# Re-sequencing of the projection, recurrence, attention and gate steps in the planner's issue order

A Trainium2 kernel in Tile, reviewed for correctness before it was run.

## The reference

~~~python
import math
import jax, jax.numpy as jnp
from jax import lax
import numpy as np
D_MODEL = 1024
BATCH = 1
SEQ = 1024
DEPTH = 1
CHUNK = 64
Q_BLOCK = 128
A_HEADS = 8
A_HEAD_DIM = 64
A_WIDTH = A_HEADS * A_HEAD_DIM
B_EXPAND = 128
B_WIDTH = D_MODEL // 2
B_HEADS = B_WIDTH // B_EXPAND
B_DK = B_EXPAND
B_DV = B_WIDTH // B_HEADS
FFN_HIDDEN = int(math.ceil((8 * D_MODEL / 3) / 256) * 256)
ALPHA = (2 * DEPTH) ** 0.25
BETA = (8 * DEPTH) ** -0.25
LN_EPS = 1e-5
RMS_EPS = 1e-6
IN_WIDTHS = [A_WIDTH, A_WIDTH, A_WIDTH, A_HEADS,
             B_WIDTH, B_WIDTH, B_WIDTH, B_WIDTH,
             D_MODEL, D_MODEL]
IN_TOTAL = int(sum(IN_WIDTHS))
IN_SPLITS = [int(s) for s in np.cumsum(IN_WIDTHS)[:-1]]
kernel_name = "fox_hgrn2_gated_hybrid_deepnorm"
def layer_norm(x, g, b):
    xf = x.astype(jnp.float32)
    mu = jnp.mean(xf, axis=-1, keepdims=True)
    var = jnp.mean(jnp.square(xf - mu), axis=-1, keepdims=True)
    y = (xf - mu) * lax.rsqrt(var + LN_EPS) * g.astype(jnp.float32) + b.astype(jnp.float32)
    return y.astype(x.dtype)
def fox_attention(q, k, v, log_f):
    B, S, H, dh = q.shape
    nb = S // Q_BLOCK
    F = jnp.cumsum(log_f, axis=1).transpose(0, 2, 1)
    kh = k.transpose(0, 2, 1, 3)
    vh = v.transpose(0, 2, 1, 3)
    qb = q.reshape(B, nb, Q_BLOCK, H, dh).transpose(1, 0, 3, 2, 4)
    fq = F.reshape(B, H, nb, Q_BLOCK).transpose(2, 0, 1, 3)
    starts = jnp.arange(nb, dtype=jnp.int32) * Q_BLOCK
    key_pos = jnp.arange(S, dtype=jnp.int32)
    scale = dh ** -0.5
    def one_block(args):
        q_i, fq_i, start = args
        s = jnp.einsum('bhqd,bhkd->bhqk', q_i, kh).astype(jnp.float32) * scale
        s = s + fq_i[..., None] - F[:, :, None, :]
        q_pos = start + jnp.arange(Q_BLOCK, dtype=jnp.int32)
        causal = key_pos[None, :] <= q_pos[:, None]
        p = jax.nn.softmax(jnp.where(causal, s, -jnp.inf), axis=-1)
        return jnp.einsum('bhqk,bhkd->bhqd', p.astype(vh.dtype), vh)
    o = lax.map(one_block, (qb, fq, starts))
    return o.transpose(1, 0, 3, 2, 4).reshape(B, S, H * dh)
def hgrn2_chunkwise(q, k, v, log_f):
    B, S, H, dk = q.shape
    dv = v.shape[-1]
    nc = S // CHUNK
    def to_chunks(t):
        return t.reshape(B, nc, CHUNK, H, t.shape[-1]).transpose(1, 0, 3, 2, 4)
    qc, kc, vc, gc = to_chunks(q), to_chunks(k), to_chunks(v), to_chunks(log_f)
    incl = jnp.tril(jnp.ones((CHUNK, CHUNK), dtype=bool))
    def step(state, inp):
        q_i, k_i, v_i, g_i = inp
        b = jnp.cumsum(g_i, axis=2)
        o_inter = jnp.einsum('bhtd,bhde->bhte', q_i * jnp.exp(b), state)
        diff = b[:, :, :, None, :] - b[:, :, None, :, :]
        decay = jnp.exp(jnp.where(incl[None, None, :, :, None], diff, -jnp.inf))
        attn = jnp.einsum('bhtd,bhtsd,bhsd->bhts', q_i, decay, k_i)
        o_intra = jnp.einsum('bhts,bhse->bhte', attn, v_i)
        b_last = b[:, :, -1:, :]
        k_dec = k_i * jnp.exp(b_last - b)
        new_state = (jnp.exp(b_last[:, :, 0, :])[..., None] * state
                     + jnp.einsum('bhsd,bhse->bhde', k_dec, v_i))
        return new_state, o_inter + o_intra
    s0 = jnp.zeros((B, H, dk, dv), jnp.float32)
    _, o = lax.scan(step, s0, (qc, kc, vc, gc))
    return o.transpose(1, 0, 3, 2, 4).reshape(B, S, H, dv)
def hybrid_mixer(x, w_in, b_f, lb, norm_g, w_pa, w_pb, w_o):
    B, S, _ = x.shape
    proj = x @ w_in
    q_a, k_a, v_a, f_a, q_b, f_b, i_b, g_b, gate_a, gate_b = jnp.split(proj, IN_SPLITS, axis=-1)
    log_fa = jax.nn.log_sigmoid(f_a.astype(jnp.float32) + b_f.astype(jnp.float32))
    shp_a = (B, S, A_HEADS, A_HEAD_DIM)
    y_a = fox_attention(q_a.reshape(shp_a), k_a.reshape(shp_a), v_a.reshape(shp_a), log_fa)
    lbh = lb.astype(jnp.float32).reshape(B_HEADS, B_DK)
    f = lbh + (1.0 - lbh) * jax.nn.sigmoid(f_b.astype(jnp.float32).reshape(B, S, B_HEADS, B_DK))
    qh = jax.nn.silu(q_b.astype(jnp.float32)).reshape(B, S, B_HEADS, B_DK)
    vh = i_b.astype(jnp.float32).reshape(B, S, B_HEADS, B_DV)
    o_b = hgrn2_chunkwise(qh, 1.0 - f, vh, jnp.log(f))
    o_b = o_b * lax.rsqrt(jnp.mean(jnp.square(o_b), axis=-1, keepdims=True) + RMS_EPS)
    o_b = o_b * norm_g.astype(jnp.float32)
    y_b = (o_b.reshape(B, S, B_WIDTH) * jax.nn.sigmoid(g_b.astype(jnp.float32))).astype(x.dtype)
    p_a = y_a @ w_pa
    p_b = y_b @ w_pb
    merged = jax.nn.sigmoid(gate_a) * p_a + jax.nn.sigmoid(gate_b) * p_b
    return merged @ w_o
def swiglu_ffn(x, w_ff_in, w_ff_out):
    h = x @ w_ff_in
    u, g = jnp.split(h, 2, axis=-1)
    return (jax.nn.silu(g) * u) @ w_ff_out
def setup_inputs(seed: int = 0) -> dict:
    key = jax.random.key(seed)
    ks = jax.random.split(key, 16)
    f32 = jnp.float32
    x = jax.random.normal(ks[0], (BATCH, SEQ, D_MODEL), f32)
    col_scale = np.ones((IN_TOTAL,), np.float32)
    col_scale[2 * A_WIDTH:3 * A_WIDTH] = BETA
    v_b_start = 3 * A_WIDTH + A_HEADS + 2 * B_WIDTH
    col_scale[v_b_start:v_b_start + B_WIDTH] = BETA
    w_in = jax.random.normal(ks[1], (DEPTH, D_MODEL, IN_TOTAL), f32) * (D_MODEL ** -0.5) * jnp.asarray(col_scale)
    b_fgate = jnp.linspace(1.0, 5.0, A_HEADS, dtype=f32)[None, :] + 0.1 * jax.random.normal(ks[2], (DEPTH, A_HEADS), f32)
    hgrn_lb_logits = 0.1 * jax.random.normal(ks[3], (DEPTH, B_WIDTH), f32)
    hgrn_norm_g = 1.0 + 0.02 * jax.random.normal(ks[4], (DEPTH, B_DV), f32)
    w_branch_a = jax.random.normal(ks[5], (DEPTH, A_WIDTH, D_MODEL), f32) * (A_WIDTH ** -0.5) * BETA
    w_branch_b = jax.random.normal(ks[6], (DEPTH, B_WIDTH, D_MODEL), f32) * (B_WIDTH ** -0.5) * BETA
    w_out = jax.random.normal(ks[7], (DEPTH, D_MODEL, D_MODEL), f32) * (D_MODEL ** -0.5) * BETA
    ln1_g = 1.0 + 0.02 * jax.random.normal(ks[8], (DEPTH, D_MODEL), f32)
    ln1_b = 0.02 * jax.random.normal(ks[9], (DEPTH, D_MODEL), f32)
    w_ff_in = jax.random.normal(ks[10], (DEPTH, D_MODEL, 2 * FFN_HIDDEN), f32) * (D_MODEL ** -0.5)
    w_ff_out = jax.random.normal(ks[11], (DEPTH, FFN_HIDDEN, D_MODEL), f32) * (FFN_HIDDEN ** -0.5) * BETA
    ln2_g = 1.0 + 0.02 * jax.random.normal(ks[12], (DEPTH, D_MODEL), f32)
    ln2_b = 0.02 * jax.random.normal(ks[13], (DEPTH, D_MODEL), f32)
    return {"x": x, "w_in": w_in, "b_fgate": b_fgate, "hgrn_lb_logits": hgrn_lb_logits,
            "hgrn_norm_g": hgrn_norm_g, "w_branch_a": w_branch_a, "w_branch_b": w_branch_b,
            "w_out": w_out, "ln1_g": ln1_g, "ln1_b": ln1_b, "w_ff_in": w_ff_in,
            "w_ff_out": w_ff_out, "ln2_g": ln2_g, "ln2_b": ln2_b}
def reference(x, w_in, b_fgate, hgrn_lb_logits, hgrn_norm_g, w_branch_a, w_branch_b,
              w_out, ln1_g, ln1_b, w_ff_in, w_ff_out, ln2_g, ln2_b):
    sm = jax.nn.softmax(hgrn_lb_logits.astype(jnp.float32), axis=0)
    lower_bounds = jnp.cumsum(sm, axis=0) - sm[0:1]
    for l in range(DEPTH):
        mix = hybrid_mixer(x, w_in[l], b_fgate[l], lower_bounds[l], hgrn_norm_g[l],
                           w_branch_a[l], w_branch_b[l], w_out[l])
        x = layer_norm(ALPHA * x + mix, ln1_g[l], ln1_b[l])
        ffn = swiglu_ffn(x, w_ff_in[l], w_ff_out[l])
        x = layer_norm(ALPHA * x + ffn, ln2_g[l], ln2_b[l])
    return x
_drawn_inputs = setup_inputs
def setup_inputs(seed=0):
    import zlib
    import numpy as np
    out = dict(_drawn_inputs(seed))
    spreads = {}
    factors = {'hgrn_norm_g': 8.0, 'ln1_g': 2.883, 'ln1_b': 2.735, 'ln2_g': 2.888, 'ln2_b': 2.747}
    for name, (base, spread) in spreads.items():
        noise = np.random.default_rng([zlib.crc32(name.encode()), seed]).standard_normal(out[name].shape)
        drawn = base * np.exp(spread * noise) if base else spread * noise
        out[name] = __import__('jax').numpy.asarray(drawn.astype(out[name].dtype))
    for name, factor in factors.items():
        out[name] = (out[name] * factor).astype(out[name].dtype)
    return out
~~~

## The kernel before

This version passed the check below.

Parts that the change does not touch are left out, as marked.

~~~python
from contextlib import ExitStack
import numpy as np
import concourse.bass as bass
from concourse import mybir
from concourse._compat import with_exitstack
F32 = mybir.dt.float32
F32R = mybir.dt.float32r
BF16 = mybir.dt.bfloat16
U16 = mybir.dt.uint16
AF = mybir.ActivationFunctionType
ALU = mybir.AluOpType
PSUM = bass.MemoryType.PSUM
DRAM = bass.MemoryType.DRAM
P = 128
S = 1024
D = 1024
KC = D // P
NT = S // P
HA, DH = 8, 64
HB = 4
NB = 512
FF = 2816
CHUNKS = [[(0, n)] if n <= NB else [(0, n - w), (n - w, w)] for n, w in
          ((128, 0), (256, 0), (384, 0), (512, 0), (640, 256), (768, 256), (896, 384), (1024, 512))]
MERGE = {"g": "s"}
SPREAD = {"s": 2, "pt": 2, "pv": 1, "g": 1, "h": 2}
LOOSE = ("ps_s", "gt", "ps_h")
FIRST = 8
WARM = 7
ROUNDS = 36
ORDER = ("b10 00", "b11 01", "b20 21", "r0", "b12 02", "q0", "r1", "b13 03", "q1", "b22 23", "r2", "q2", "q3", "e0", "e1", "r3",
         "e2", "e3", "e4", "e5", "e6", "e7", "a0", "g0", "a1", "g1", "a2", "g2", "a3", "g3", "a4", "g4", "a5", "g5", "a6", "g6", "a7", "g7")
MARGIN = 1.06
SLACK = 400.0
SWITCH = 300.0
RING = 3
ALPHA = 2.0 ** 0.25
LN_EPS = 1e-5
RMS_EPS = 1e-6
LEVELS = (64, 32, 16, 8, 4, 2, 1)
MASKS = 1 + 4 * 62 + 64
BIG = 1e30
class Queue:
    def __init__(self, plan, engine, name):
        self.plan, self.engine, self.name = plan, engine, name
    def __getattr__(self, method):
        return lambda *args, **kw: self.plan.add(self, method, args, kw)
def o_bytes(ap):
    return ap.partition_size() * ap.free_size() * 4
class Plan:
    LAT = {"PE": 197.0, "ACT": 131.0, "DVE": 128.0, "POOL": 66.0, "SP": 2400.0}
    OWN = {"PE": 0.0, "ACT": 0.0, "DVE": 127.0, "POOL": 60.0, "SP": 2400.0}
    SOFT, LANDS, RATE = 950.0, 1050.0, 190.0
    SETS = {AF.Exp: 0, AF.Ln: 0, AF.Sigmoid: 1, AF.Silu: 2}
    def __init__(self, tc):
        self.tc = tc
        self.calls, self.tiles, self.log, self.first = [], {}, {}, {}
        self.queues, self.rank = {}, []
        self.early = 0
        self.lands = []
        self.loose = set()
        self.behind = ()
    def queue(self, name, engine):
        q = self.queues[name] = Queue(self, engine, name)
        return q
    def tile(self, pool, shape, dt, tag, name, bufs):
        t = pool.tile(shape, dt, tag=tag, name=name, bufs=bufs)
        self.tiles[t.tensor.name] = [tag, bufs, 0, 0.0]
        return t
    @staticmethod
    def box(ap):
        t = ap.tensor
        dims = ap.ap
        if str(ap.space).endswith(bass.MemoryType.DRAM):
            lo = ap.offset
            return t.name, (0, 1, lo, lo + 1 + sum(s * (n - 1) for s, n in dims))
        if str(ap.space).endswith(bass.MemoryType.PSUM):
            return t.name, (0, P, 0, 1 << 30)
        step = max(dims[0][0], 1)
        p0, lo = divmod(ap.offset, step)
        return t.name, (p0, p0 + dims[0][1], lo, lo + 1 + sum(s * (n - 1) for s, n in dims[1:]))
    def add(self, q, method, args, kw):
        outs, ins = [], []
        flat = list(args) + [v for k, v in kw.items() if k != "accum_out"]
        for i, v in enumerate(flat):
            if isinstance(v, bass.AP):
                (outs if i == 0 else ins).append(v)
        if "accum_out" in kw:
            outs.append(kw["accum_out"])
        if method == "copy_predicated" or "accum_op" in kw:
            ins.append(outs[0])
        n = len(self.calls)
        self.rank.append(n - self.early)
        pred = set(self.behind)
        names = set()
        for writes, aps in ((False, ins), (True, outs)):
            for ap in aps:
                name, b = self.box(ap)
                bank = str(ap.space).endswith(bass.MemoryType.PSUM)
                names.add(name)
                seen = self.log.setdefault(name, [])
                keep = []
                for e in seen:
                    m, w, c = e
                    hit = c[0] < b[1] and b[0] < c[1] and c[2] < b[3] and b[2] < c[3]
                    if hit and m != n and (w or writes or bank and self.calls[m][0] is not q):
                        pred.add(m)
                    if not (writes and m != n and b[0] <= c[0] and c[1] <= b[1] and b[2] <= c[2] and c[3] <= b[3]):
                        keep.append(e)
                keep.append((n, writes, b))
                self.log[name] = keep
        fresh = sorted(x for x in names if x in self.tiles)
        for name in fresh:
            self.tiles[name][2] += 1
            self.first.setdefault(name, n)
        both = sum(str(v.space).endswith("SB") and v.free_size() > 128 for v in ins) > 1
        self.lands.append(self.LANDS + o_bytes(outs[0]) / self.RATE if q.name == "POOL" and method == "dma_start" else 0.0)
        self.calls.append((q, method, args, kw, pred, names, fresh, self.cost(q.name, method, outs, ins, kw), both))
    def cost(self, eng, method, outs, ins, kw):
        o = outs[0]
        n = o.free_size()
        psum = any(str(a.space).endswith(bass.MemoryType.PSUM) for a in ins)
        if eng == "PE":
            dt = ins[0].dtype
            if method == "transpose":
                return 109.0
            if dt == F32:
                return 2 * max(112.0, n / 1.2 + 2)
            return n / 2.4 + 13.4 if n > 128 else 111.0
        if eng == "ACT":
            d = n / 1.2 + (52 if psum else 94) + 95 * (o.partition_size() == DH)
            if "accum_out" in kw:
                d += 93
            return d + 93 * sum(isinstance(kw.get(x), bass.AP) for x in ("scale", "bias"))
        if eng == "DVE":
            scal = sum(1 for a in ins if a.free_size() == 1 and n > 1)
            two = method in ("tensor_scalar", "tensor_copy") and not psum
            if method == "reciprocal":
                return 90.0
            if method == "tensor_tensor_scan":
                return n * 2.1 + 69
            if method == "copy_predicated":
                return n * 1.3 + 69
            if method == "bn_stats":
                n = ins[0].free_size()
            return n * (0.5208 if two else 1.0417) + 69 + 61 * min(scal, 2)
        if eng == "POOL":
            if method == "dma_start":
                return self.SOFT
            if method == "tensor_tensor" and kw.get("op") == ALU.pow:
                return 500 + 260 * n
            if method == "tensor_scalar":
                return n * 0.833 + 244
            return n * 2.35
        near = ins[0] if str(o.space).endswith(bass.MemoryType.DRAM) else o
        rate = 235.0 if near.partition_size() == DH else 220.0 if ins[0].ap[0][0] == 0 else 350.0
        return float(o.nbytes()) / rate
    def kind(self, call):
        return next((self.SETS.get(x) for x in call[2] if isinstance(x, AF)), None)
    def schedule(self, slack, wait):
        calls = self.calls
        tiles = {k: list(v) for k, v in self.tiles.items()}
        users = [[] for _ in calls]
        left = []
        for i, c in enumerate(calls):
            left.append(len(c[4]))
            for m in c[4]:
                users[m].append(i)
        ready = [0.0] * len(calls)
        self.took, self.after, self.users = [0.0] * len(calls), [], users
        gave = {}
        avail = {q: [] for q in self.queues}
        free = {q: 600.0 for q in self.queues}
        dma_free = 0.0
        ring = [0.0] * RING
        under_way = [0.0] * 8
        fifo, slots = {}, {}
        for name, i in sorted(self.first.items(), key=lambda kv: (self.turn[kv[1]], kv[1])):
            tag, bufs = self.tiles[name][:2]
            fifo.setdefault(tag, []).append(name)
            slots.setdefault(tag, [(0.0, "")] * bufs)
        head = dict.fromkeys(fifo, 0)
        for tag in fifo:
            fifo[tag].reverse()
        held = set()
        table = None
        order = {q: [] for q in self.queues}
        for i, c in enumerate(calls):
            if not left[i]:
                avail[c[0].name].append(i)
        done = 0
        self.times = [0.0] * len(calls)
        while done < len(calls):
            best = None
            for q, av in avail.items():
                for i in av:
                    t = max(free[q], ready[i])
                    ok = True
                    need = {}
                    for name in calls[i][6]:
                        if name in held:
                            continue
                        tag = self.tiles[name][0]
                        k = need.get(tag, 0)
                        if tag not in LOOSE and name not in self.loose and (len(fifo[tag]) <= k or fifo[tag][-1 - k] != name):
                            ok = False
                            break
                        if len(slots[tag]) <= k:
                            ok = False
                            break
                        t = max(t, sorted(slots[tag])[k][0] + 60)
                        need[tag] = k + 1
                    if not ok:
                        continue
                    if self.lands[i]:
                        t = max(t, ring[-RING])
                    if q == "SP":
                        t = max(t, under_way[-8])
                    if q == "ACT":
                        kind = self.kind(calls[i])
                        if kind is not None and kind != table:
                            t += wait
                    if best is None or (t, self.rank[i]) < best[:2]:
                        best = (t, self.rank[i], i, q)
            if best is None:
                raise RuntimeError("no call can be placed")
            t, _, i, q = best
            c = calls[i]
            avail[q].remove(i)
            d = c[7] * (1 if q in ("PE", "SP") else MARGIN)
            if q == "DVE" and c[8]:
                d += 0.7 * min(d, max(0.0, free["POOL"] - t))
# ... lines 233 to 361 left out
def trunk(ctx: ExitStack, tc, a: dict, out: bass.AP):
# ... lines 363 to 366 left out
    cst = ctx.enter_context(tc.tile_pool(name="cst", bufs=1))
    root = ctx.enter_context(tc.tile_pool(name="root", bufs=1))
    ps = ctx.enter_context(tc.tile_pool(name="ps", bufs=1, space=PSUM))
    dram = ctx.enter_context(tc.tile_pool(name="dram", bufs=1, space=DRAM))
    BUFS = {"x": 5, "v": 1, "m": 1, "qk": 6, "kb": 4, "pf": 4, "hl": 2, "ph": 4, "tt": 4, "gt": 2,
            "wr0": 1, "wr1": 1, "wh0": 2, "wh1": 2, "wl0": 2, "wl1": 2}
    BANKS = dict(SPREAD)
    for t in MERGE:
        BANKS["s"] += BANKS[t]
    ALL = tuple(t for t, n in sorted(SPREAD.items()) for _ in range(n))
    def bank(tag, name):
        tag = MERGE.get(tag, tag)
        return plan.tile(ps, [P, NB], F32, "ps_" + tag, name, BANKS[tag])
    def take(tag, shape, name, dt=F32):
        return plan.tile(root, [P] + shape, dt, tag, name, BUFS[tag])
# ... lines 382 to 385 left out
    def small(shape, name, bufs=4, tag=None):
        return plan.tile(cst, shape, F32, "c_" + (tag or name), name, bufs)
    def keep(shape, name, dt=F32, tag=None):
        return plan.tile(cst, shape, dt, "k_" + (tag or name), name, 1)
    def const(name, shape, dt=F32, tag=None):
        t = plan.tile(cst, shape, dt, "k_" + (tag or name), name, 1)
# ... lines 392 to 465 left out
    xa = take("m", [KC, NB], "xa_r")
    b11 = block(0, 0, ("kb", "kb"), "b11")
    b21 = block(1, 0, ("pf", "pf"), "b21")
    ring = [0]
# ... lines 470 to 474 left out
    def v_mul(p, T, o, first, outer=False):
        more = {} if first else {"skip_group_check": True}
        A = vops[p]
        for t, c in ((t, c) for t in range(4) for c in range(4)) if not outer else ((t, c) for c in range(4) for t in range(4)):
            mm3(o[t], A[0][c][:, blk(t)], A[1][c][:, blk(t)], T[0][c], T[1][c], first and c == 0, c == 3, more)
    for k, b, A, p, o in ((0, b11, A11, "p1", vx), (1, b21, A12, "p2", vy)):
        T = stationary4("v" + p)
# ... lines 482 to 498 left out
        v_mul(p, T, o, True, p == "p1")
    b12 = block(0, 1, ("qk", "qk"), "b12")
    b22 = block(1, 1, ("qk", "qk"), "b22")
    load(b12)
    load(b22)
    box1 = take("x", [4, S], "box1")
    plan.loose.add(box1.tensor.name)
# ... lines 506 to 513 left out
    for t in range(4):
        act.copy(p1v[t], vx[t])
    T1, T2, T4, T3 = rows(b12), rows(b22), rows(b21), rows(b11)
    for dst, x, y in ((T1, T1, T3), (T2, T2, T1), (T4, T4, T2)):
        for c in range(4):
            dve.tensor_sub(dst[c], x[c], y[c])
    split4(A22, a22)
    def product(p, src, o, first):
        T = stationary4("v" + p)
# ... lines 523 to 529 left out
    nf_d = dram.tile([HA, S], F32, name="nf_d")
    def forget_gates():
        LO, NC = 32, KC + 4
# ... lines 533 to 539 left out
        f_d = dram.tile([HA, S], F32, name="f_d")
# ... lines 541 to 551 left out
        BH = NT * HA
# ... lines 553 to 569 left out
    def forget_sums(nf, fz):
        BH = NT * HA
# ... lines 572 to 608 left out
    for c in range(4):
        dve.tensor_sub(a22[c], f(A12[0][c]), a22[c])
        dve.tensor_add(a22[c], a22[c], f(A12[1][c]))
        split(vops["p3"][0][c], vops["p3"][1][c], a22[c])
    b22 = block(1, 1, ("hl", "hl"), "b22_2")
    load(b22)
    product("p3", rows(b22), vy, False)
    for t in range(4):
        dve.tensor_add(p1v[t], vx[t], p1v[t])
# ... lines 618 to 623 left out
    ya_d = dram.tile([4, 2, 2, DH, S], F32, name="ya_d")
    v_d = dram.tile([HA, P, NT, 2, DH], F32, name="v_d")
# ... lines 626 to 629 left out
    qk_d = dram.tile([4, 4, P, S], F32, name="qk_d")
# ... lines 631 to 642 left out
    b_d = dram.tile([3, HB, P, S], F32, name="b_d")
    def slot(box, i):
        return box[:, i, :].rearrange("p (c t) -> p c t", t=P)
    def mul(name, n, src, o, first):
        lane = lanes[0]
        lanes[0] ^= 1
        T = [take(f"w{x}{lane}", [4, P], f"T{name}{n}{x}", F32R) for x in "hl"]
# ... lines 650 to 655 left out
    def strassen_pair(name, srcs, raws, banks, perm, put):
        for src, t in zip(srcs, raws):
            sync.dma_start(t, src)
        b11, b12, b21, b22 = quarters(*raws)
        p1, p5 = (half("ph", f"{name}_{i}") for i in ("p1", "p5"))
        oa, ob = (bank(t, f"{name}_{t}") for t in banks)
        def pv(o):
            return o.rearrange("p (j c t) -> p c j t", c=2, t=P) if perm else o
        def sv(t):
            return t.rearrange("p (c j t) -> p c j t", c=2, t=P) if perm else t
        mul(name, "p1", b11, oa, True)
        act.copy(sv(p1), pv(oa))
        dve.tensor_sub(b12, b12, b11)
        mul(name, "p2", b21, ob, True)
        dve.tensor_add(sv(p1), pv(ob), sv(p1))
        put(0, 0, p1, sv)
        t2 = take("tt", [4, P], f"w{name}_t2")
        dve.tensor_sub(t2, b22, b12)
        mul(name, "p6", t2, oa, False)
        u2 = half("tt", f"{name}_u2")
        act.copy(sv(u2), pv(oa))
        mul(name, "p5", b12, ob, True)
        dve.tensor_sub(b11, t2, b11)
        mul(name, "p7", b11, oa, False)
        act.copy(sv(p5), pv(oa))
        dve.tensor_add(sv(p5), pv(ob), sv(p5))
# ... lines 682 to 684 left out
        put(0, 1, pv(oa), sv)
        mul(name, "p3", b22, ob, False)
        dve.tensor_add(sv(u2), pv(ob), sv(u2))
        put(1, 0, u2, sv)
# ... lines 689 to 724 left out
    gate_d = dram.tile([2, KC, P, S], F32, name="gate_d")
    part_d = dram.tile([KC, 2, P, NB], F32, name="part_d")
    def gate_early(n, u, tag):
        sync.dma_start(u, a["w_g"][divmod(2 * n + 1, KC)])
        b12, b22 = u[:, :4], u[:, 4:]
        dve.tensor_sub(b12, b22, b12)
        for k, (p, src) in enumerate((("p3", b22), ("p7", b12))):
            o = bank(tag, f"ge{n}_{k}")
            mul(f"ge{n}", p, src, o, True)
# ... lines 734 to 736 left out
    def gate_late(n, raws, banks):
        at = [divmod(2 * n + j, KC) for j in range(2)]
        name = f"gl{n}"
        for j in range(2):
            sync.dma_start(raws[j], a["w_g"][at[j]])
        b11, b12, b21, b22 = quarters(*raws)
        oa, ob = (bank(t, f"{name}_{t}") for t in banks)
        def store(j, hf, t):
            i, fb = at[j]
            sync.dma_start(gate_d[i, fb, :, hs(hf)], t)
        (p1, x), (p3, p7) = ((t[:, 0], t[:, 1]) for t in (take("qk", [2, NB], f"{name}_{i}") for i in "ab"))
        mul(name, "p1", b11, oa, True)
        act.copy(p1, oa)
        dve.tensor_sub(b12, b12, b11)
        mul(name, "p2", b21, ob, True)
        dve.tensor_add(p1, ob, p1)
        store(0, 0, p1)
        dve.tensor_sub(b22, b22, b12)
        mul(name, "p6", b22, oa, False)
        act.copy(x, oa)
        mul(name, "p5", b12, ob, True)
        dve.tensor_add(x, ob, x)
        for k, t in enumerate((p3, p7)):
# ... lines 760 to 763 left out
        store(1, 1, x)
        dve.tensor_sub(b21, b21, b22)
        mul(name, "p4", b21, oa, False)
        dve.tensor_add(p7, oa, p7)
        store(0, 1, p7)
    def qk_load(h):
        p, i = divmod(h, 2)
        me = slice(i * DH, (i + 1) * DH)
        q2, k2, kl = full("qk", f"q2_{h}", F32R), full("kb", f"k2_{h}", F32R), full("kb", f"kl_{h}", F32R)
        for t, ns in ((q2, (0, 1)), (k2, (2, 2)), (kl, (3, 3))):
            for j, n in enumerate(ns):
                sync.dma_start(f(t)[j * DH:(j + 1) * DH], qk_d[p, n, me])
        return q2, k2, kl
    def attention(h):
        p, i = divmod(h, 2)
        if True:
            plan.behind = tuple(scored[:max(h - 1, 0)][-1:])
            q2, k2, kl = qk_load(h)
            plan.behind = ()
            r = 2 - 2 * (h % 2)
# ... lines 784 to 791 left out
            for qb in range(NT):
# ... lines 793 to 802 left out
                for ci, (c0, w) in enumerate(CHUNKS[qb]):
                    sc = bank("s", f"s{h}_{qb}_{ci}")
                    mm(sc[:, :w], q2[:, blk(qb)], k2[:, c0:c0 + w], start=True, stop=False)
                    mm(sc[:, :w], q2[:, blk(qb)], kl[:, c0:c0 + w], start=False, stop=True)
                    tail = min(w, 2 * P) if c0 + w == n else 0
                    for o, m in ((0, w - tail), (w - tail, tail)):
# ... lines 809 to 855 left out
    yb_d = dram.tile([4, P, S], F32, name="yb_d")
# ... lines 857 to 979 left out
    pairs = 0
    for step in ORDER:
        kind, n = step[0], int(step[1])
        if kind in "bq":
# ... lines 984 to 999 left out
    ZTAGS = ["kb"] * 4 + ["hl"] * 2 + ["qk"] * 2
    YTAGS = ["qk"] * 4 + ["pf"] * 4
# ... lines 1002 to 1020 left out
    CYC = ("g", "h", "s", "s", "s")
# ... lines 1022 to 1071 left out
    BC = (("s", "h", "s"), ("s", "h", "s"))
    for n in range(KC // 2):
        raw = raw_load(a["w_p"][0, n], [2, 4, P], f"wp0_{n}", n % 2)
        b11, b21, b12, b22 = raw[:, 0, :2], raw[:, 0, 2:], raw[:, 1, :2], raw[:, 1, 2:]
        ta, tb = (take("tt", [4, P], f"tp{x}_{n}") for x in "ab")
        T1, T2, T3, T4 = ta[:, :2], ta[:, 2:], tb[:, :2], tb[:, 2:]
        wa = half_split(raw[:, 0], 0, f"wpa_{n}")
        dve.tensor_sub(T1, b12, b11)
        dve.tensor_sub(T2, b22, T1)
        wb = half_split(ta, 1, f"wpb_{n}")
        dve.tensor_sub(T3, b22, b12)
        dve.tensor_sub(T4, b21, T2)
        wc = half_split(tb, 0, f"wpc_{n}")
        wd = half_split(b22, 1, f"wpd_{n}")
        oa, ob, oc = (bank(t, f"pps0_{n}{x}") for t, x in zip(BC[n % 2], "abc"))
        def mul(o, w, k, op, first):
# ... lines 1088 to 1172 left out
    WT = (("pf", "pf"), ("pf", "pf"), ("qk", "qk"))
# ... lines 1174 to 1204 left out
    SA, SB = ([bank(t, f"o{n}_{i}") for i, t in enumerate(tags)] for n, tags in
# ... lines 1206 to 1221 left out
    def normalise(t):
# ... lines 1223 to 1236 left out
        if t < 4:
            r1, r2 = (by4(half("gt", f"r{i}_{t}")) for i in range(2))
        else:
            r1, r2 = (by4(x) for x in (half(("ph", "tt")[t % 2], f"r1_{t}"), r2s[t // 2 - 2][:, t % 2, :]))
        for g, r in enumerate((r1, r2)):
            tp = bank("pt", f"x1t{t}_{g}")
            for c in range(4):
# ... lines 1244 to 1249 left out
        if t < 4:
            return
        late.append((s_, r1, r2))
        if t < NT - 1:
            first_sums(*late[-1], t)
            next_sums(*late[-1])
    def first_sums(s_, r1, r2, t):
        s1 = by4(half("gt", f"s1r{t}"))
        dve.tensor_add(s1, r1, r2)
        split(S1[0][:, :, s_], S1[1][:, :, s_], s1)
    def next_sums(s_, r1, r2):
        dve.tensor_sub(r1, f(X11[0])[:, :, s_], r1)
        dve.tensor_add(r1, r1, f(X11[1])[:, :, s_])
        dve.tensor_sub(r2, r2, r1)
    r2s = None
    w = wo_T("p1")
# ... lines 1266 to 1303 left out
    FC = FF // P
    NP = FC // 2
    a_d = dram.tile([7, NP, P, NB], F32, name="a_d")
# ... lines 1307 to 1312 left out
    TSLOTS = ("qk", "qk", "qk", "qk", "wr0", "wr1")
# ... lines 1314 to 1328 left out
    class Chunk:
# ... lines 1330 to 1338 left out
        def sums(self, *names):
            g, u = self.g, self.u
            b11, b12, b21, b22 = g[:, :4], u[:, :4], g[:, 4:], u[:, 4:]
            for n in names:
                self.r[n] = take("tt", [4, P], f"t{n}_{self.c}")
                x, y = {"1": (b12, b11), "2": (b22, self.r.get("1")), "3": (b22, b12), "4": (b21, self.r.get("2"))}[n]
                dve.tensor_sub(self.r[n], x, y)
        def T(self, n, apart=False):
# ... lines 1347 to 1350 left out
    OPS = {"p1": X11, "p2": X12, "p4": X22}
# ... lines 1352 to 1356 left out
    def mul(k, n, o, first, apart=False):
        product(o, k.T(n, apart), OPS[n], first)
    def activations(c, a0, a1):
        ars[c] = (a0, a1)
        if c % 2:
            j = c // 2
# ... lines 1363 to 1371 left out
    e_d = dram.tile([FIRST, 2, P, NB], F32, name="e_d")
    def first_half(cs):
# ... lines 1374 to 1377 left out
        for n, nm in enumerate(("p1", "p2")):
            for c in cs:
                T = stationary(gs[c][:, 4 * n:4 * n + 4], f"Te{nm}_{c}", True)
# ... lines 1381 to 1400 left out
    def chunk(k):
# ... lines 1402 to 1423 left out
        act.activation(p1, p1, AF.Silu)
        a0, a1 = ring(f"ar{c}_0"), ring(f"ar{c}_1")
        dve.tensor_mul(a1, u3, p1)
        dve.tensor_add(u2, kc, u2)
        dve.tensor_mul(a0, u2, sl)
        activations(c, a0, a1)
    first_sums(*late[-1], NT - 1)
    summed = len(plan.calls) - 1
# ... lines 1432 to 1453 left out
    S2 = OPS["p6"] = operand("x", "xs2")
    for s_, r1, r2 in late:
        split(S2[0][:, :, s_], S2[1][:, :, s_], r2)
    for k, o in zip(ks, banks):
        mul(k, "p6", o[1], True)
        k.u2 = half("ph", f"u2_{k.c}")
        dve.tensor_add(k.u2, o[1], k.p1)
    for s_, r1, r2 in late:
        split(S3[0][:, :, s_], S3[1][:, :, s_], r1)
    for k, o in zip(ks, banks):
        k.sums("3")
        mul(k, "p7", o[1], False)
    T3s = [k.T("p3") for k in ks]
    S4 = OPS["p3"] = operand("x", "xs4")
    for s_, r1, r2 in late:
        dve.tensor_sub(r2, f(X12[0])[:, :, s_], r2)
        dve.tensor_add(r2, r2, f(X12[1])[:, :, s_])
        split(S4[0][:, :, s_], S4[1][:, :, s_], r2)
    for k, o, T in zip(ks, banks, T3s):
        u3 = ring(f"u3_{k.c}")
# ... lines 1474 to 1477 left out
        dve.tensor_mul(u3, u3, k.p1)
        k.a1 = u3
    for k, o, T in zip(ks, banks, T3s):
        product(o[2], T, S4, False)
        dve.tensor_add(k.u2, o[2], k.u2)
        a0 = ring(f"ar{k.c}_0")
        dve.tensor_mul(a0, k.u2, k.sl)
        activations(k.c, a0, k.a1)
    for c in range(2, FC):
        if c in (14, 17):
# ... lines 1488 to 1496 left out
    GR = [(i, min(2, NP - i)) for i in range(0, NP, 2)]
    chain = [take(tag, [4, 2, NB], f"chain{i}") for i, tag in enumerate("vm")]
    turns["x"] = 0
    B = {"11": 0, "12": 1, "21": 2, "22": 3}
# ... lines 1501 to 1525 left out
    XS = ("x",) * 5
# ... lines 1527 to 1586 left out
def _constants():
# ... lines 1588 to 1590 left out
    causal = np.tile(np.concatenate([causal, causal.T], axis=1), (1, NT // 2))
    lmask = np.zeros((P, 2, MASKS), np.uint16)
    for L in LEVELS:
        nw = 64 // L
        for c in range(2):
# ... lines 1596 to 1598 left out
            else:
                lmask[:, c, 4 * nw - 7:8 * nw - 7] = np.tile(m, 4)
# ... lines 1601 to 1651 left out
def kernel(**inputs):
# ... lines 1653 to 1657 left out
    for name, v in {**_layout(**inputs), **_constants()}.items():
        arrays["in_" + name] = v
        args[name] = nc.dram_tensor("in_" + name, v.shape, mybir.dt.from_np(v.dtype), kind="ExternalInput").ap()
    out = nc.dram_tensor("out_y", (S, D), F32, kind="ExternalOutput").ap()
# ... lines 1662 to 1666 left out
~~~

## The change

The change rewrites the `ORDER` table, which fixes the order in which projection pairs (`b`, `q`), recurrent heads (`r`), early and late gate products (`e`, `g`) and attention heads (`a`) are handed to the planner. It spreads the tensor-engine projections between the recurrent heads, starts the third and fourth recurrent heads earlier, and moves `g0` to `g6` behind later attention heads. The arithmetic of each step stays as it was. The aim is a shorter planned schedule with fewer idle spans.

~~~diff
--- before.py
+++ after.py
@@ -27,10 +27,10 @@
 LOOSE = ("ps_s", "gt", "ps_h")
 FIRST = 8
 WARM = 7
 ROUNDS = 36
-ORDER = ("b10 00", "b11 01", "b20 21", "r0", "b12 02", "q0", "r1", "b13 03", "q1", "b22 23", "r2", "q2", "q3", "e0", "e1", "r3",
-         "e2", "e3", "e4", "e5", "e6", "e7", "a0", "g0", "a1", "g1", "a2", "g2", "a3", "g3", "a4", "g4", "a5", "g5", "a6", "g6", "a7", "g7")
+ORDER = ("b10 00", "b11 01", "b20 21", "r0", "q0", "b12 02", "r1", "q1", "b13 03", "r2", "b22 23", "q2", "r3", "e0", "q3", "e1",
+         "e2", "e3", "e4", "e5", "e6", "e7", "a0", "a1", "g0", "a2", "g1", "a3", "a4", "g2", "a5", "g3", "a6", "a7", "g4", "g5", "g6", "g7")
 MARGIN = 1.06
 SLACK = 400.0
 SWITCH = 300.0
 RING = 3
~~~

## The check

The check is the build for the chip, then a run in the instruction-level simulator with its race detector on. The run must end, and the outputs must be finite and agree with the reference within bounds. The ways it can end:

A. it passes
B. a data race: two accesses to the same memory (SBUF, PSUM or DRAM) that nothing orders, a PSUM bank conflict among them
C. a semaphore race: a wait that different increments can meet, or an increment or clear that is not ordered with a wait and can change what the wait sees
D. deadlock or hang: instructions wait on each other for ever, whether the build finds the cycle, the simulator stops, or the run times out
E. NaN or inf turns up in an output or on the way
F. wrong values: finite, but they differ from the reference by more than the check allows
G. a read of memory that was never written or still holds another tile's data, or an access out of bounds
H. the build refuses the kernel: no space, an operand or instruction that the hardware rules do not allow, or a check of the builder such as low-precision accumulation
I. the chip stops the program with an error

## The review, before the run

`ORDER` is more than a priority list. The loop `for step in ORDER` calls the step bodies in this order, and `Plan.add` derives every dependency from the calls already logged. A read takes an edge from a write only if that write was logged earlier. If the read is logged first, the later write takes a write-after-read edge (`if hit and m != n and (w or writes ...)`). Moving a consumer in front of its producer therefore changes which data it reads, and the planner cannot put that right.

**Same set of steps.** Both tables hold six `b` pairs, `q0..3`, `r0..3`, `e0..7`, `a0..7` and `g0..7`, each once. No step is lost or doubled, so the total number of `mul` calls and of `lanes[0] ^= 1` toggles is unchanged.

**Attention inputs (`qk_d`).** `qk_load(h)` reads `qk_d[p, n, me]` with `p = h // 2`. All of `q0..q3` stand before `a0`. Safe.

**Gate partials.** `gate_late(n)` needs the products of `gate_early(n)`. All of `e0..e7` still stand before `g0`. Safe.

**Attention chaining.** `scored[:max(h-1, 0)][-1:]` depends only on earlier attention heads, and `a0..a7` stay ascending. Safe.

**Recurrent inputs (`b_d`, shape `[3, HB, P, S]`).** The names read as kind and head, so `"b10 00"` gives kinds 1 and 0 of head 0, and `"b20 21"` gives kind 2 of heads 0 and 1. The token-major product at the start appears to cover `v_a` and `i_b` (two column halves of 512). That leaves three feature-major kinds for `b_d`: query, forget and output gate, with kind 2 the output gate `g_b`.

The reference multiplies `sigmoid(g_b)` into each normalised head, and `yb_d` is one `[P, S]` plane per head. The natural reader of `b_d[2, h]` is therefore recurrent step `r{h}`.

Producers against consumers in the new table:
- `r0`: `b10 00` and `b20 21` come before it. Safe.
- `r1`: `b11 01` and `b20 21` come before it. Safe.
- `r2`: `b12 02` comes before it, but `"b22 23"` comes immediately **after** it.
- `r3`: `b13 03` and `b22 23` come before it. Safe.

The old table had `"b22 23", "r2"`, and both tables have `"b20 21", "r0"`. Each kind-2 pair stood directly before the first head that would need it, which supports the dependency.

If `r2` loads `b_d[2, 2]` inside its own step, no write to that range has been logged. The load gets no predecessor for the data, and the store from `b22 23` is ordered behind the load. The DRAM tile already exists through other heads' stores, but this plane has never been written. The simulator holds NaN there, which would pass through the gate multiply into `yb_d[2]`. The order is fixed by the write-after-read edge, so this is not a race.

The alternative is that the gate is read in a later step, such as a deferred finish or a pass after the loop. The recurrence body and the dispatch body are not shown, so this remains open.

**Slots and deadlock.** Tiles of a tag are queued by `self.turn`. Each step appears to take and finish its own tiles, apart from tiles that live across steps in both versions. Issue in program order gives a feasible allocation as long as the live count per tag is unchanged. Moving `g0` behind `a1` adds no tile that lives across steps in the visible code. `pairs` may pick tags or banks by count, and the order among `b` and `q` changed; this is a small risk.

**PSUM.** Bank boxes cover the whole tile, and any cross-engine access to a bank adds an edge. Reordering does not weaken that.

**DMA through DRAM.** The Trainium skill's page "DMA: Bandwidth & Descriptors" says a dependent DMA must wait for the first one's completion. Tile supplies that wait only for a write that precedes the read in program order, so it gives no help to `r2`.

**Numerics and shapes.** Both are unchanged within each step.

The place that deserves the least trust is `"r2", "b22 23"`.

Chances: A 0.32, B 0.02, C 0.01, D 0.05, E 0.20, F 0.03, G 0.34, H 0.02, I 0.01.

Forecast: G.

## The result

The version produced NaN or inf.

~~~text
NonfiniteError: b_d_188 has 65536 nan elements, 100%
~~~

## The repair

A later version passed the same check. Against the failing version:

~~~diff
--- before.py
+++ after.py
@@ -22,20 +22,20 @@
 FF = 2816
 CHUNKS = [[(0, n)] if n <= NB else [(0, n - w), (n - w, w)] for n, w in
           ((128, 0), (256, 0), (384, 0), (512, 0), (640, 256), (768, 256), (896, 384), (1024, 512))]
 MERGE = {"g": "s"}
 SPREAD = {"s": 2, "pt": 2, "pv": 1, "g": 1, "h": 2}
 LOOSE = ("ps_s", "gt", "ps_h")
 FIRST = 8
 WARM = 7
 ROUNDS = 36
-ORDER = ("b10 00", "b11 01", "b20 21", "r0", "q0", "b12 02", "r1", "q1", "b13 03", "r2", "b22 23", "q2", "r3", "e0", "q3", "e1",
-         "e2", "e3", "e4", "e5", "e6", "e7", "a0", "a1", "g0", "a2", "g1", "a3", "a4", "g2", "a5", "g3", "a6", "a7", "g4", "g5", "g6", "g7")
+ORDER = ("b10 00", "b20 21", "b11 01", "r0", "q0", "b12 02", "r1", "b22 23", "q1", "r2", "b13 03", "q2", "e0", "r3", "q3", "e1",
+         "e2", "e3", "e4", "e5", "e6", "e7", "a0", "a1", "g0", "a2", "a3", "g1", "a4", "g2", "a5", "a6", "g3", "a7", "g4", "g5", "g6", "g7")
 MARGIN = 1.06
 SLACK = 400.0
 SWITCH = 300.0
 RING = 3
 ALPHA = 2.0 ** 0.25
 LN_EPS = 1e-5
 RMS_EPS = 1e-6
 LEVELS = (64, 32, 16, 8, 4, 2, 1)
 MASKS = 1 + 4 * 62 + 64
~~~

## Why

**The lines.** The fault is in the rewritten table, where `"r2"` comes before `"b22 23"`. The version before had `"b22 23", "r2"`.

**Why the table decides data flow.** The loop `for step in ORDER` calls the step bodies in table order, and `Plan.add` logs each access as it is called. Apart from the calls in `plan.behind`, an access takes an edge only from overlapping accesses already in `self.log` (`if hit and m != n and (w or writes ...)`). A read logged after a write waits for that write. A read logged before the write takes no edge from it, and the later write takes a write-after-read edge on the read instead. The planner may move calls only within those edges, so it cannot put the write back in front.

**Order of events.**
1. By its name, `"b22 23"` makes kind 2 of heads 2 and 3, so it writes `b_d[2, 2]` and `b_d[2, 3]` (`b_d` has shape `[3, HB, P, S]`).
2. `r2` is called first and logs a load from `b_d[2, 2]`. No write overlapping that range is in the log, so the load has no producer to wait for.
3. `"b22 23"` is called next. Its store to that range is placed behind the load.
4. The load reads DRAM that nothing has written, which the simulator has filled with NaN.

**The numbers.** One plane `b_d[k, h]` is 128 × 1024 = 131072 elements. The message counts 65536 = 128 × 512, which is half a plane, the size of a `[P, NB]` transfer. The figure of 100% fits a load of a region of which nothing had yet been written.

**Elimination by the runs.** Both passing tables place `b10 00`, `b11 01` and `b20 21` before `r0`, `b12 02` before `r1`, and `b22 23` before `r2`. The failing table keeps all of these except the last. `b13 03` stands before `r3` in all three tables. The `q` steps stand in the same order against the `r` steps in the failing and repaired tables. Among the steps that write `b_d` by their names, `r2` ahead of `b22 23` is the only thing peculiar to the failing version.

**The repair.** It puts `"b22 23"` after `"r1"` and before `"q1"` and `"r2"`. The store is then logged first, the load in `r2` takes a read-after-write edge, and it reads real data. This cures the fault and does not merely silence the check.

This explanation does not need the other moves:
- the exchange of `"b20 21"` and `"b11 01"`, since both stay before `r0`;
- `"b13 03"` moved behind `r2`, which is allowed because it is needed only by `r3`;
- `"e0"` moved in front of `r3`, where the version before also had it; the printed lines of `gate_early` do not touch `b_d`;
- the re-spacing of the `a` and `g` steps.

Exchanging only `"r2"` and `"b22 23"` in the failing table should be enough for this fault (not run).

**Not settled.** The body of the recurrent step and the dispatch of `b` steps are left out, so the load line itself is not seen. Which quantity kind 2 holds is inferred. Which half of the plane the message counts cannot be told from it.

## On a chip

Yes, it would do harm: the edges in `Plan.add` put the load ahead of the store that should feed it, so a chip would also read whatever bytes the `b_d` plane held before, and head 2 would be computed from them. This rests on the kernel's code; nothing shown says what those bytes would be, so the result might be finite and simply wrong.

## The review in hindsight

The review named the cause and chose another letter. The deciding step was the comparison of producers with consumers in the new table: "`r2`: `b12 02` comes before it, but `"b22 23"` comes immediately **after** it." It then read `Plan.add` correctly: the load gets no predecessor, the store is ordered behind it, and there is no race.

The slip lies between that analysis and the forecast. The review wrote that "The simulator holds NaN there, which would pass through the gate multiply into `yb_d[2]`", which describes a nonfinite value, and still gave G 0.34 against 0.20 for E. It did not ask how a load from never-written DRAM would show itself. The plane is filled with NaN, so the loaded data is nonfinite at once. The tool named `b_d` itself, not `yb_d`.

It also kept 0.32 for a pass, because a later step might have been the reader of kind 2. The recurrence body that would have closed this is left out above. The old table's placement of each kind-2 pair directly before the first head that needs it was the best evidence available, and the review used it.

## What to carry to other kernels

When a table or priority list also fixes the order in which calls are logged, treat each reordering as a change of data flow: a consumer logged before its producer gets no edge from it, and the producer is ordered behind the read. For every buffer that carries data between steps, list which step writes each plane and which first reads it, and check every pair against the new order. Where the early read meets memory that nothing has written, and such memory is filled with NaN, the inversion may be reported as a nonfinite value in that buffer; where older data stands there, the read takes stale values and may show no NaN.
